# A change to a kernel

A Trainium2 kernel in raw Bass. Each change is traced through the code before it is run; then its result is given, and at the end why.

## The inputs

From the reference program:

~~~python
D_MODEL = 1024
BATCH = 1
SEQ = 512
DEPTH = 2
N_MIXERS = 2
N_MLA = (DEPTH + 1) // 2
N_HGRN = DEPTH // 2
MLA_HEADS = 8
MLA_Q_LORA = 512
MLA_KV_LORA = 256
MLA_NOPE = 128
MLA_ROPE = 64
MLA_V = 128
ROPE_BASE = 10000.0
ATTN_BLOCK = 128
HGRN_HEADS = 8
HGRN_DK = D_MODEL // HGRN_HEADS
HGRN_DV = D_MODEL // HGRN_HEADS
HGRN_CHUNK = 32
D_FF = 4 * D_MODEL
EPS = 1e-6
CHUNK = 64
Q_BLOCK = 128
A_HEADS = 8
A_LAT = 128
IDX_HEADS = 8
IDX_DIM = 64
TOPK_MAX = 256
A_Q_COLS = A_HEADS * A_LAT
A_IN_COLS = A_Q_COLS + A_LAT + IDX_HEADS * IDX_DIM + IDX_DIM + IDX_HEADS
B_HEADS = D_MODEL // 256
B_DK = D_MODEL // B_HEADS
B_DV = 2 * B_DK
B_IN_COLS = 2 * D_MODEL + 2 * (B_HEADS * B_DV)
D_FF_2 = 2816
CONV_W = 3
N_A = (DEPTH + N_MIXERS - 1) // N_MIXERS
N_B = DEPTH // N_MIXERS
_drawn_inputs = setup_inputs
def setup_inputs(seed=0):
    out = dict(first_inputs(seed))
    for name, value in second_inputs(seed + 1).items():
        if name != "x":
            out[name + "_2"] = value
    return out
def setup_inputs(seed=0):
    import zlib
    import numpy as np
    out = dict(_drawn_inputs(seed))
    spreads = {}
    factors = {'hgrn_lb_logits': 7.977,
     'norm_mix_g_2': 3.666,
     'norm_ffn_g_2': 5.184,
     'a_q_g_2': 8.0,
     'a_k_g_2': 8.0,
     'a_iq_g_2': 8.0,
     'a_ik_g_2': 8.0,
     'b_out_g_2': 8.0,
     'f_conv_b_2': 8.0}
    for name, (base, spread) in spreads.items():
        noise = np.random.default_rng([zlib.crc32(name.encode()), seed]).standard_normal(out[name].shape)
        drawn = base * np.exp(spread * noise) if base else spread * noise
        out[name] = __import__('jax').numpy.asarray(drawn.astype(out[name].dtype))
    for name, factor in factors.items():
        out[name] = (out[name] * factor).astype(out[name].dtype)
    return out
~~~

## The kernel

This version passes the check below. Parts that the changes do not touch are left out, as marked.

~~~python
from contextlib import ExitStack
import numpy as np
import concourse.bass as bass
from concourse import mybir
F32 = mybir.dt.float32
F32R = mybir.dt.float32r
I32 = mybir.dt.int32
ALU = mybir.AluOpType
ACT = mybir.ActivationFunctionType
P = 128
T = 512
TB = T // P
# ... lines 13 to 15 left out
SLAB = 2048
# ... lines 17 to 68 left out
    def __init__(self, sem, per=1, credit=0):
        self.sem, self.per, self.credit = sem, per, credit
    def at(self, j, i=0):
        return self.sem, i * self.per + (j + 1 + self.credit)
# ... lines 73 to 76 left out
class Stage:
    SEVEN = False
    def __init__(self, before, turns, slabs):
        self.turns, self.slabs, self.before = turns, slabs, before
# ... lines 81 to 88 left out
        self.first, at = [], 0
        self.loaded_at = []
        for q, s in enumerate(slabs):
            self.first.append(at)
# ... lines 93 to 108 left out
    def raw_free(self, q, i=0):
        if q >= 2:
            return i * self.per + self.base + self.first[q - 1]
# ... lines 112 to 124 left out
    def at(self, p, h):
        return self.UPS + 2 * p + h
# ... lines 127 to 138 left out
def turns_from(eng, n, body):
# ... lines 140 to 142 left out
    elif n > 2:
        with eng.Fori(1, n) as i:
            body(i, False)
def program(nc, x, positions, norm_gains, mla_w_in, mla_q_norm, mla_kv_norm, mla_w_uq, mla_w_ukv, mla_w_o, hgrn_w_in,
# ... lines 147 to 149 left out
    with ExitStack() as ctx:
# ... lines 151 to 163 left out
        def tile(t, c, width=T):
            return t[:, bass.ds(c * width, width)]
        raw = [sb(f"raw{r}", SLAB) for r in range(2)]
# ... lines 167 to 170 left out
        g_hi, g_lo = sb("g_hi", DC * T, F32R), sb("g_lo", DC * T, F32R)
# ... lines 172 to 198 left out
        HALF = T // 2
        KS = DC // 2
        def over(name, width, at, dt=F32R):
            return nc.alloc_sbuf_tensor_at(name, [P, width], dt, offset=at)
        s12_hi, s12_lo = over("s12_hi", KS * T, ret_at + 4 * 2 * T), over("s12_lo", KS * T, F_at + 4 * 6 * T)
        s4_hi, s4_lo = over("s4_hi", KS * HALF, ret_at), over("s4_lo", KS * HALF, F_at + 4 * 10 * T)
        chain = F[:, 2 * T:6 * T]
        by_token = F[:, 12 * T:20 * T]
        kept = [tile(acc, k) for k in range(KS)]
        s12, s4 = [tile(acc, KS + k) for k in range(2)], tile(acc, KS + 2)[:, 0:HALF]
        second_square = [tile(acc, KS + 3), log_ms]
# ... lines 210 to 215 left out
        at = 0
# ... lines 217 to 240 left out
        row_tiles = [(tile(F, 6 * TB + k, P), n, c0) for k, (n, c0) in
                     enumerate([(VEC - NORMS, NORMS), (16, 128), (88, CONV0), (88, CONV0 + 88), (88, CONV0 + 176),
# ... lines 243 to 297 left out
        SEVENS = FF // D - 1
        def mlp_stages(l):
# ... lines 300 to 302 left out
            def quarter(t, k, n):
                return down[:, t * DC + k * KS:t * DC + (k + 1) * KS, n * T:(n + 1) * T]
            sevens = []
            for t in range(SEVENS):
                quarters = [Slab(KS, units, lambda i, t=t, n=n: [(0, T, quarter(t, 1, n))], across=True) for n, units in ((0, 14), (1, 0))]
# ... lines 308 to 329 left out
        def ffn_stages(l):
            up = kpn(f_w_up_2[l])
            def blocks(n, first, size):
                pairs = [Slab(DC, 2, lambda i, j=j: [(0, P, up[:, :, bass.ds(i * D + (first + j) * P, P)]),
                                                     (P, P, up[:, :, bass.ds(i * D + FF2 + (first + j) * P, P)])])
                         for j in range(size)]
                if l == 1 and first:
                    down = kpn(f_w_down_2[l])
                    return stage(n, pairs + [Slab(kc, kc // 2, lambda i, k=first + k, kc=kc, c=c: [(0, T, down[:, k:k + kc, c:c + T])],
                                                  across=True) for c in (0, T) for k, kc in ((0, 4), (4, size - 4))])
                return stage(n, pairs + [plain(f_w_down_2[l], k0=lambda i: i * DC + first, kc=size,
# ... lines 341 to 374 left out
        def seven_raw(st, p):
            return chain if p in IN_CHAIN else raw[st.slot(5 if p in IN_SECOND else 4)]
# ... lines 377 to 387 left out
        def raw_view(slot, s):
            if s.across:
                return raw[slot][:, 0:s.kc * T].rearrange("p (k n) -> p k n", k=s.kc)
            return raw[slot][:, 0:s.kc * s.units * P].rearrange("p (k n) -> p k n", k=s.kc)
# ... lines 392 to 409 left out
        class Norm:
# ... lines 411 to 431 left out
            def sum_tokens(self, pe, c, column, groups):
# ... lines 433 to 436 left out
                for t in range(0, T, 32):
                    k, there = column(t // P), slice(t % P, t % P + 32)
# ... lines 439 to 493 left out
        class RoundedSum(Norm):
# ... lines 495 to 511 left out
            def round(self, act, i):
                act.wait_ge(sq_used.sem, i * self.per + self.base + 3)
                act.copy(self.high, self.total).then_inc(self.high_ready.sem, 1)
            def rest(self, dve, i):
                dve.wait_ge(*self.high_ready.at(0, i))
                dve.tensor_tensor(self.low, self.total, self.high.bitcast(F32), ALU.subtract).then_inc(self.low_ready.sem, 1)
# ... lines 518 to 528 left out
        class Split:
# ... lines 530 to 536 left out
            def round(self, act, dst, c, i=0):
                act.wait_ge(*self.whole.at(c, i))
                act.copy(dst, self.tiles[c % 2]).then_inc(self.high.sem, 1)
            def rest(self, dve, dst, hi, c, i=0):
                dve.wait_ge(*self.high.at(c, i))
                dve.tensor_tensor(dst, self.tiles[c % 2], hi.bitcast(F32), ALU.subtract).then_inc(self.low.sem, 1)
# ... lines 543 to 546 left out
        def unit_chunk(pe, st, j, k, kc, hi, lo, k0=0, used=None, begun=False):
            r = st.bank(j)
            w = slice(k * P, k * P + P)
# ... lines 550 to 555 left out
            elif used:
                last.then_inc(used.sem, 1)
        def unit(pe, st, j, kc, hi, lo, i=0, k0=0, ready=None):
# ... lines 559 to 563 left out
        def units_together(pe, st, js, pre, i):
            for j in js:
                open_unit(pe, st, j, i)
            for k in range(DC):
                w = slice(k * P, k * P + P)
# ... lines 569 to 589 left out
        def arrived(eng, st, j, i=0):
# ... lines 591 to 594 left out
        def emptied(eng, st, j, i=0):
            eng.wait_ge(bank_free[st.bank(j)], st.uses(j, i) + 1)
        FIRST, SECOND, BOTH = slice(0, T // 2), slice(T // 2, T), slice(0, T)
# ... lines 598 to 600 left out
        class LateNorm:
# ... lines 602 to 612 left out
            def low_piece(self, dve, n):
                c, there = PIECES[n]
                dve.wait_ge(*self.high.at(n))
                dve.scalar_tensor_tensor(tile(a_lo, c)[:, there], tile(hT, c)[:, there], self.column(c),
                                         tile(a_hi, c)[:, there].bitcast(F32), ALU.mult, ALU.subtract).then_inc(self.low.sem, 1)
# ... lines 618 to 630 left out
            def rest(self, dve, c, src=lambda c: tile(hT, c)):
                dve.wait_ge(*self.high.at(c))
                dve.scalar_tensor_tensor(tile(a_lo, c), src(c), self.column(c), tile(a_hi, c).bitcast(F32),
                                         ALU.mult, ALU.subtract).then_inc(self.low.sem, 1)
# ... lines 635 to 646 left out
        class PostNorm:
# ... lines 648 to 654 left out
            def dve(self, dve, then=None):
                dve.wait_ge(*self.norm.ready())
                for c in range(DC + 1):
                    if c < DC:
                        if c:
                            dve.wait_ge(*self.added.at(c - 1))
                        dve.scalar_tensor_tensor(self.scaled_in, tile(acc, c), gain("norm", self.gain_at + c), self.rstd,
                                                 ALU.mult, ALU.mult).then_inc(self.scaled.sem, 1)
                        dve.wait_ge(*self.scaled.at(c))
                        dve.tensor_tensor(tile(hT, c), tile(hT, c), self.scaled_in, ALU.add).then_inc(self.added.sem, 1)
                    if c >= 1 and then:
                        then.rest(dve, c - 1)
        def nth_a11(k):
            return 2 * k
        def nth_s3(k):
            return 2 * k + 1
        def nth_raw(k):
            return 2 * KS + 3 * k
        def nth_s12(k):
            return 2 * KS + 3 * k + 1
        def nth_s4(k):
            return 2 * KS + 3 * k + 2
        def nth_sum3(k):
            return k
        def nth_sum2(k):
            return KS + 3 * k + 1
        def nth_sum4(k):
            return KS + 3 * k + 2
        class MlpPostNorm:
            def __init__(self, gain_at, total, st):
                self.norm, self.total, self.gain_at = AddedNorm(DC, total), total, gain_at
                self.st, self.turn = st, st.turns - 1
# ... lines 687 to 690 left out
                self.first_sum, self.first_log, self.first_rstd = (shared(f"first_{n}") for n in ("sum", "log", "rstd"))
# ... lines 692 to 697 left out
            def last_units(self, pe, turn_sums):
                st, i = self.st, self.turn
                def half(j, there, k):
                    o, r, w = self.product_bank(j, there), st.bank(j), slice(k * P, k * P + P)
                    xh, xl = tile(g_hi, k)[:, there], tile(g_lo, k)[:, there]
# ... lines 703 to 717 left out
                for k in range(DC):
                    if k == DC - 2:
                        pe.wait_ge(log_ready.sem, self.norm.gbase)
                        pe.wait_ge(*self.totals.at(1))
                        pe.matmul(self.first_bank[:, FIRST], ones[:], self.total[:, FIRST], start=True,
                                  stop=True).then_inc(self.first_sum.sem, 1)
# ... lines 724 to 729 left out
            def next_units(self, pe, st, pre):
                js = (0, 1, 2)
                def high(n, js):
                    c, there = PIECES[n]
                    w = slice(c * P, c * P + P)
# ... lines 735 to 740 left out
                def low(n, js):
                    c, there = PIECES[n]
                    w = slice(c * P, c * P + P)
# ... lines 744 to 771 left out
            def act(self, act, then):
# ... lines 773 to 781 left out
                act.wait_ge(*self.first_sum.at(0))
# ... lines 783 to 845 left out
        class Attention:
# ... lines 847 to 865 left out
            def pe(self, pe, i, score, values):
                for s in range(self.n + 4):
# ... lines 868 to 870 left out
                    if 0 <= t < self.n:
                        pe.wait_ge(*self.normed.at(t, i))
                        for kb in range(t % TB + 1):
                            k = slice(kb * P, kb * P + P)
# ... lines 875 to 887 left out
            def dve(self, dve, i, bias, out_lo, out_hi):
                for s in range(self.n + 6):
                    if s < self.n:
                        w, r = self.keys(s), slice(s % RING, s % RING + 1)
# ... lines 892 to 900 left out
                    if 0 <= t < self.n:
                        w, r = self.keys(t), slice(t % RING, t % RING + 1)
# ... lines 903 to 908 left out
                    if s >= 6 and s - 6 == hh * TB + TB - 1:
                        dve.wait_ge(*self.out_hi.at(hh, i))
                        dve.tensor_tensor(out_lo(hh), self.o_bank(hh, i)[:], out_hi(hh).bitcast(F32),
                                          ALU.subtract).then_inc(self.out_lo.sem, 1)
            def act(self, act, i, out_hi):
                for s in range(self.n + 5):
                    t = s - 3
                    if 0 <= t < self.n:
                        w = self.keys(t)
                        act.wait_ge(*self.turned.at(t, i))
                        act.copy(self.pt[t % 2][:, 0:w], self.t_bank(t, i)[:, 0:w]).then_inc(self.turned_out.sem, 1)
                    if s < self.n:
                        w, r = self.keys(s), slice(s % RING, s % RING + 1)
# ... lines 922 to 927 left out
                    if s >= 5 and s - 5 == hh * TB + TB - 1:
                        act.wait_ge(*self.out.at(hh, i))
                        act.copy(out_hi(hh), self.o_bank(hh, i)[:]).then_inc(self.out_hi.sem, 1)
# ... lines 931 to 956 left out
        class Mlp:
            def __init__(self, l):
# ... lines 959 to 963 left out
                self.x_sums = shared("mlp_x_sums", 4 * KS, SEVENS)
                self.x_high, self.x_low = (shared(f"mlp_x_{k}", 5 * KS, SEVENS) for k in ("high", "low"))
# ... lines 966 to 968 left out
            LEFT, RIGHT = slice(0, HALF), slice(HALF, T)
            def rows(self, p, k, b):
                at = b * P
                if p in (0, 1, 5, 6):
                    at += (k if p in (0, 5) else KS + k) * T + (HALF if p in (5, 6) else 0)
                    return g_hi[:, at:at + P], g_lo[:, at:at + P]
                if p in (2, 4):
                    at += k * T + (HALF if p == 4 else 0)
                    return s12_hi[:, at:at + P], s12_lo[:, at:at + P]
                at += k * HALF
                return s4_hi[:, at:at + P], s4_lo[:, at:at + P]
            def rows_ready(self, p, k):
                return (nth_a11 if p == 0 else nth_s3 if p == 5 else nth_raw if p in (1, 6) else nth_s4 if p == 3 else nth_s12)(k)
            def sum_bank(self, st, p, b):
                if p in (0, 4, 5):
                    return psum[st.bank(st.at(0, b))]
                if p == 1:
                    return psum[st.bank(st.at(1, b))]
                return aux[b if p == 6 else 2 + b]
            def seven_pe(self, pe, st, t):
                for p in range(st.PRODUCTS):
                    for b in range(2):
                        if p in (0, 1):
# ... lines 992 to 997 left out
                        for k in range(KS):
                            if b == 0:
                                if k == 0:
                                    pe.wait_ge(*w_low_at(st, p))
                                if k == KS // 2:
                                    pe.wait_ge(lo_split, st.split(p))
                                pe.wait_ge(*self.x_low.at(self.rows_ready(p, k) if p < 2 else 5 * KS - 1, t))
                            r, w = st.place(p, k // 2), slice(k % 2 * T, k % 2 * T + T)
# ... lines 1006 to 1008 left out
                            last = pe.matmul(o[:], xh, w_lo[r][:, w], start=False, stop=k == KS - 1, skip_group_check=True)
                        last.then_inc(unit_done, 1)
            def pe(self, pe):
                for t, st in enumerate(self.sevens):
# ... lines 1013 to 1021 left out
                for m in range(DC - 2):
# ... lines 1023 to 1026 left out
                    for k in range(DC):
                        if m == 0:
                            pe.wait_ge(*self.split.low.at(k))
                        unit_chunk(pe, st, DC + m, k, DC, g_hi, g_lo, begun=True)
# ... lines 1031 to 1033 left out
                for b in range(there.start // P, there.stop // P):
                    at = b * D + m * P
                    pe.matmul(o[:, b * P:b * P + P], by_token[:, at:at + P], ident[:], start=b == there.start // P, stop=False,
                              is_transpose=True, skip_group_check=True)
            def act(self, act, h_at, then, to):
                self.pre.act(act, h_at)
                def weights(st, p, h):
                    r = st.place(p, h)
# ... lines 1042 to 1067 stand in the diff
                for j in range(DC):
                    emptied(act, self.st, j)
                    self.split.free(act, j)
                    act.activation(self.square[j % 2], self.relu[j % 2], ACT.Square).then_inc(self.split.whole.sem, 1)
                    act.wait_ge(*self.split.whole.at(j))
                    act.copy(tile(g_hi, j), self.square[j % 2]).then_inc(self.split.high.sem, 1)
                for c in range(DC - 2):
                    emptied(act, self.st, DC + c)
# ... lines 1076 to 1078 left out
            def dve(self, dve, then):
                self.pre.adds(dve)
                dve.wait_ge(*self.pre.norm.ready())
                def relu(st, j):
                    bank = arrived(dve, st, j)
                    dve.scalar_tensor_tensor(self.relu[j % 2], bank[:], 0.0, rstd, ALU.max, ALU.mult).then_inc(*taken(st, j))
                def weights(st, p):
                    r = st.place(p, 0)
                    dve.wait_ge(*w_high_at(st, p, 0))
                    dve.tensor_tensor(w_lo[r][:], seven_raw(st, p)[:, 0:2 * T], w_hi[r][:].bitcast(F32),
                                      ALU.subtract).then_inc(w_low, 1)
                def first_rows(t, k):
                    z = kept[k]
                    dve.wait_ge(*self.x_high.at(nth_a11(k), t))
                    dve.tensor_tensor(tile(g_lo, k)[:, self.LEFT], z[:, self.LEFT], tile(g_hi, k)[:, self.LEFT].bitcast(F32),
                                      ALU.subtract).then_inc(self.x_low.sem, 1)
# ... lines 1095 to 1103 stand in the diff
                    dve.tensor_tensor(s[:, self.LEFT], x[:, self.RIGHT], z[:, self.RIGHT], ALU.subtract).then_inc(self.x_sums.sem, 1)
                    dve.scalar_tensor_tensor(s[:, self.RIGHT], z[:, self.LEFT], -1.0, x[:, self.RIGHT], ALU.mult,
                                             ALU.subtract).then_inc(self.x_sums.sem, 1)
                    dve.wait_ge(*self.x_sums.at(nth_sum2(k), t))
                    dve.scalar_tensor_tensor(s4, x[:, self.LEFT], -1.0, s[:, self.RIGHT], ALU.mult,
                                             ALU.subtract).then_inc(self.x_sums.sem, 1)
                    dve.wait_ge(*self.x_high.at(nth_raw(k), t))
                    dve.tensor_tensor(tile(g_lo, j), x, tile(g_hi, j).bitcast(F32), ALU.subtract).then_inc(self.x_low.sem, 1)
                    dve.wait_ge(*self.x_high.at(nth_s12(k), t))
                    dve.tensor_tensor(tile(s12_lo, k), s, tile(s12_hi, k).bitcast(F32), ALU.subtract).then_inc(self.x_low.sem, 1)
                    dve.wait_ge(*self.x_high.at(nth_s4(k), t))
                    dve.tensor_tensor(tile(s4_lo, k, HALF), s4, tile(s4_hi, k, HALF).bitcast(F32),
                                      ALU.subtract).then_inc(self.x_low.sem, 1)
                def add(st, p, b, to, first=False, flip=False):
                    bank = self.sum_bank(st, p, b)
                    if first:
                        return dve.tensor_copy(to, bank[:])
                    if flip:
                        return dve.scalar_tensor_tensor(to, to, -1.0, bank[:], ALU.mult, ALU.subtract)
                    return dve.tensor_tensor(to, bank[:], to, ALU.add)
                def block_of(b, n):
                    return by_token[:, b * D + n * T:b * D + n * T + T]
                def sums(st, t, p):
                    first, final = t == 0, t == SEVENS - 1
                    for b in range(2):
                        dve.wait_ge(unit_done, st.done(st.at(p, b)))
                        alpha = bank_free[st.bank(st.at(0, b))]
                        if p == 0:
                            add(st, p, b, block_of(b, 0), first).then_inc(alpha, 1)
                        elif p == 1:
                            dve.wait_ge(alpha, st.uses(st.at(0, b)) + 1)
                            add(st, p, b, block_of(b, 0)).then_inc(bank_free[st.bank(st.at(1, b))], 3)
                        elif p == 2:
                            add(st, p, b, block_of(2 + b, 1), first).then_inc(sums_taken, 1)
                        elif p == 3:
                            add(st, p, b, block_of(b, 1), first).then_inc(sums_taken, 1)
                        elif p == 4:
                            dve.wait_ge(*taken_sums(st, 2 + b))
                            add(st, p, b, block_of(b, 1), flip=final).then_inc(alpha, 1)
                        elif p == 5:
                            add(st, p, b, block_of(2 + b, 0), first).then_inc(sums_taken, 1)
                            add(st, p, b, block_of(2 + b, 1), flip=final).then_inc(alpha, 2)
                        else:
                            dve.wait_ge(*taken_sums(st, 4 + b))
                            add(st, p, b, block_of(2 + b, 0)).then_inc(sums_taken, 1)
# ... lines 1149 to 1160 stand in the diff
                            weights(st, p + 2)
                st = self.st
                for j in range(DC + 1):
                    if j < DC:
                        relu(st, j)
                    if j >= 1:
                        dve.wait_ge(*self.split.high.at(j - 1))
                        dve.tensor_tensor(tile(g_lo, j - 1), self.square[(j - 1) % 2],
                                          tile(g_hi, j - 1).bitcast(F32), ALU.subtract).then_inc(self.split.low.sem, 1)
# ... lines 1170 to 1175 left out
        class OutProj:
# ... lines 1177 to 1192 left out
            def act(self, act):
                for m in range(DC):
                    bank = arrived(act, self.st, m)
                    self.post.norm.square(act, bank[:], m)
                    act.copy(tile(acc, m), bank[:]).then_inc(*taken(self.st, m))
# ... lines 1198 to 1233 left out
        out_hg = OutProj(st_hg_o, g_hi, g_lo, post_hg)
# ... lines 1235 to 1268 left out
        class Ffn:
            def __init__(self, l):
# ... lines 1271 to 1275 left out
                for k, (st, first, size) in enumerate(st_ffn[l]):
                    self.parts.append((st, first, size, Split(size, st.turns), shared("ffn_tap2", 2 * size, st.turns),
# ... lines 1278 to 1280 left out
            def by_token(self, first):
                return self.l == 1 and first > 0
# ... lines 1283 to 1290 left out
            def down_by_token(self, pe, st, size, split):
# ... lines 1292 to 1294 left out
                for n in range(2):
                    for b in range(TB):
                        if n == 0:
                            emptied(pe, st, 2 * size - RING + b)
                        elif b == 0:
# ... lines 1300 to 1304 left out
                    for u in range(size // 2):
# ... lines 1306 to 1308 left out
                        def products(b, k):
                            w = slice(k * T, k * T + T)
                            xh, xl = (tile(g, 2 * u + k)[:, b * P:b * P + P] for g in (g_hi, g_lo))
# ... lines 1312 to 1317 left out
                            elif k == 1 and last:
# ... lines 1319 to 1331 left out
            def pe(self, pe):
                for st, first, size, split, *_ in self.parts:
                    def block(i, start):
                        start = start and first == 0
# ... lines 1336 to 1341 left out
                        if self.by_token(first):
                            self.down_by_token(pe, st, size, split)
                            return
                        unit_pair(pe, st, 2 * size, size, g_hi, g_lo, i, lambda c: split.low.at(c, i))
                        for m in range(2, DC):
                            unit(pe, st, 2 * size + m, size, g_hi, g_lo, i)
                    turns_from(pe, st.turns, block)
            def act(self, act, h_at):
                self.pre.act(act, h_at)
                l = self.l
                for st, first, size, split, tap2, tap1, tap0, silu in self.parts:
                    def block(i):
                        for j in range(size):
                            for s in range(2):
                                c = i * DC + first + j + s * FF2C
# ... lines 1357 to 1364 left out
                            act.copy(tile(g_hi, j), self.x[1][j % 2]).then_inc(split.high.sem, 1)
                        if self.by_token(first):
                            for n in range(2):
                                for b in range(n, TB, n + 1):
                                    bank = self.out_arrived(act, st, size, n, b)
                                    act.copy(acc[:, bass.ds(b * D + n * T, T)], bank[:]).then_inc(act_out.sem, 1)
                    turns(act, st.turns, block)
            def dve(self, dve, then=None):
                dve.wait_ge(*self.pre.norm.ready())
                l = self.l
                for st, first, size, split, tap2, tap1, tap0, silu in self.parts:
                    def block(i):
                        def rest(j):
                            dve.wait_ge(*split.high.at(j, i))
                            dve.tensor_tensor(tile(g_lo, j), self.x[1][j % 2], tile(g_hi, j).bitcast(F32),
                                              ALU.subtract).then_inc(split.low.sem, 1)
                        for j in range(size):
                            for s in range(2):
# ... lines 1383 to 1387 left out
                                for k in (1, 0):
                                    back = 2 - k
                                    dve.wait_ge(*(tap2 if k else tap1).at(n, i))
                                    dve.scalar_tensor_tensor(
                                        u[:, back:T], x[:, 0:T - back], conv_col(l, k, i * DC + first + j + s * FF2C),
# ... lines 1393 to 1398 left out
                        if self.by_token(first):
# ... lines 1400 to 1403 left out
                        for m in range(DC):
# ... lines 1405 to 1407 left out
                            if first and then and m >= 1:
# ... lines 1409 to 1419 left out
        ret_v_hi, ret_v_lo = ([tile(g, RV + b) for b in range(ret_wide)] for g in (g_hi, g_lo))
        ret_v_last = tile(F, 13)
        ret_s_hi, ret_s_lo = ([tile(g, b) for b in range(ret_wide)] for g in (g_hi, g_lo))
# ... lines 1423 to 1434 left out
        n_ret = RoundedSum(RET_HEADS, RET_DV, ret_squares, tile(g_hi, RV - 1), tile(g_lo, RV - 1), ret_one)
# ... lines 1436 to 1441 left out
        def _(sp):
            sp.dma_start(acc[:].rearrange("p (t d) -> p t d", t=TB),
                         x.rearrange("a (t p) d -> p (a t) d", p=P)).then_inc(x_in, 16)
            def row_parts():
                for dst, src in row_loads:
                    sp.dma_start(dst, src).then_inc(rows_in, 16)
# ... lines 1448 to 1455 left out
            def first_quarter(st):
# ... lines 1457 to 1461 left out
                sp.dma_start(chain.rearrange("p (k n) -> p k n", k=KS), st.quarter(0, 0)).then_inc(chain_in, 16)
            for st in stages:
                def load(i):
                    for q, s in enumerate(st.slabs):
# ... lines 1466 to 1476 left out
                        elif st.slab_base + q >= 2:
# ... lines 1478 to 1492 left out
        def _(pool):
# ... lines 1494 to 1510 left out
            def q_refine(g):
                s = slice(g * DSA_COLS, (g + 1) * DSA_COLS)
# ... lines 1513 to 1518 left out
                pool.tensor_tensor(q_work[:, s], three.to_broadcast([P, DSA_COLS]), q_work[:, s],
                                   ALU.subtract).then_inc(q_step.sem, 1)
# ... lines 1521 to 1526 left out
                pool.tensor_tensor(q_rstd_neg[:, s], zero.to_broadcast([P, DSA_COLS]), q_rstds[:, s],
                                   ALU.subtract).then_inc(rstd_ready.sem, 1)
            def seven_low(st, p):
                r = st.place(p, 1)
                pool.wait_ge(*w_high_at(st, p, 1))
                for n, passed in ((0, hi_split), (1, lo_split)):
                    w = slice(n * T, (n + 1) * T)
                    pool.tensor_tensor(w_lo[r][:, w], seven_raw(st, p)[:, 2 * T + n * T:2 * T + (n + 1) * T],
                                       w_hi[r][:, w].bitcast(F32), ALU.subtract).then_inc(passed, 2)
# ... lines 1536 to 1558 left out
            for st in stages:
                def split(i):
                    for q, s in enumerate(st.slabs):
# ... lines 1562 to 1566 left out
                        for m in range(s.units):
                            j = st.first[q] + m
# ... lines 1569 to 1573 left out
                            elif halves_apart:
                                pool.wait_ge(*first_halves.at(0))
                            elif st.base + j >= RING:
# ... lines 1577 to 1579 left out
                            if s.across:
                                src = raw[st.slot(q)][:, m * DC * P:(m + 1) * DC * P].rearrange("p (k n) -> p k n", k=DC)
# ... lines 1582 to 1586 left out
                            if n:
                                first = pool.tensor_scalar(hi[:, 0:n], src[:, 0:n], 1.0, 0.0, ALU.mult, ALU.add)
                            if halves_apart:
                                first.then_inc(half_high.sem, 1)
                                pool.wait_ge(*half_high.at(j if begins else 2))
                                half = pool.tensor_tensor(lo[:, 0:n], src[:, 0:n], hi[:, 0:n].bitcast(F32), ALU.subtract)
# ... lines 1593 to 1598 left out
                            if n and not halves_apart:
                                pool.tensor_tensor(lo[:, 0:n], src[:, 0:n], hi[:, 0:n].bitcast(F32), ALU.subtract)
                            pool.tensor_tensor(lo[:, n:], src[:, n:], hi[:, n:].bitcast(F32),
                                               ALU.subtract).then_inc(lo_split, 1)
# ... lines 1603 to 1612 left out
        def _(act):
# ... lines 1614 to 1619 left out
            def sine(k, dst, src):
                act.wait_ge(*angle_ready.at(k))
                act.activation(dst, src, ACT.Sin).then_inc(sin_ready.sem, 1)
# ... lines 1623 to 1645 left out
            def mla_heads(st, i):
                def copied(j, dst):
                    bank = arrived(act, st, j)
                    act.copy(dst, bank[:]).then_inc(*taken(st, j))
                for j, dst in ((0, qn[0]), (1, qn[1]), (KEYS[0], kn[0]), (KEYS[1], kn[1]), (PAIR, qn[2]), (PAIR + 1, qn[3])):
                    copied(j, dst)
                for b in range(TB - 1):
                    act.wait_ge(*mla_v_done.at(b, i))
                    act.copy(vtok[b], aux[b][:])
                arrived(act, st, VALUES)
                act.copy(vtok[TB - 1], aux[TB - 1][:]).then_inc(*taken(st, VALUES))
# ... lines 1657 to 1659 left out
            for t, st in enumerate(st_mla):
# ... lines 1661 to 1678 left out
            def hg_turned(i):
                act.wait_ge(*hg_v_turned.at(0, i))
                act.copy(hg_v, aux[2][:]).then_inc(hg_v_ready.sem, 1)
                act.wait_ge(*hg_k_turned.at(0, i))
                act.copy(hg_kT, aux[1][:]).then_inc(hg_kT_ready.sem, 1)
            def hg_normed(i):
                act.wait_ge(*hg_o.at(0, i))
                for g in range(TB):
                    s = slice(g * P, g * P + P)
# ... lines 1688 to 1694 left out
                for g in range(TB):
                    s = slice(g * P, g * P + P)
# ... lines 1697 to 1723 left out
            def rel_relu(r):
# ... lines 1725 to 1727 left out
                elif r >= 4:
# ... lines 1729 to 1752 left out
            act.copy(wi_tok[:], wi_cols).then_inc(wi_ready.sem, 1)
# ... lines 1754 to 1770 left out
            def q_root(g):
                s = slice(g * DSA_COLS, (g + 1) * DSA_COLS)
# ... lines 1773 to 1782 left out
            def q_take(q):
# ... lines 1784 to 1787 left out
                act.copy(tile(acc, q), bank[:]).then_inc(*taken(st_dsa, Q0 + q))
            for h in range(IDX_HEADS):
                rel_relu(IDX_HEADS + h)
                rel_scale(IDX_HEADS + h)
                if h == 4:
                    act.wait_ge(*c_turned.at(0))
                    act.copy(dsa_c, aux[2][:]).then_inc(c_ready.sem, 1)
# ... lines 1795 to 1813 left out
            def ret_head(st, i, h, last):
# ... lines 1815 to 1819 left out
                def scores_high(b):
                    w = T - b * P
                    act.wait_ge(*ret_s_ready.at(b, h))
                    act.copy(ret_s_hi[b][:, 0:w], ret_s[b][:, 0:w]).then_inc(ret_s_high.sem, 1)
# ... lines 1824 to 1831 left out
                for m in range(RV):
                    act.wait_ge(*ret_o.at(m, h))
                    n_ret.square(act, aux[2 + m % 2][:], m, h)
                    act.copy(ret_raw[m], aux[2 + m % 2][:]).then_inc(ret_raw_ready.sem, 1)
# ... lines 1836 to 1848 left out
        def _(dve):
# ... lines 1850 to 1873 left out
            for n, part in enumerate(TWO_PI):
                step(dve.scalar_tensor_tensor(reduced, cycles, -part, reduced if n else angle, ALU.mult, ALU.add))
            for k, (rows_t, n, c0) in enumerate(row_tiles):
# ... lines 1877 to 1894 left out
            dve.tensor_tensor(z[2], l1, z[0], ALU.subtract).then_inc(setup_lb_diff[0], 1)
# ... lines 1896 to 1917 left out
            def rotate(st, j, dst, done):
# ... lines 1919 to 1926 left out
                dve.tensor_tensor(dst, tmp[0], tmp[1], ALU.add).then_inc(done.sem, 1)
# ... lines 1928 to 1956 left out
            def hg_take(j, dst, i):
                bank = arrived(dve, st_hg, j, i)
                dve.tensor_tensor(dst, bank[:], hg_factor, ALU.mult).then_inc(*taken(st_hg, j))
            def hg_before(i):
# ... lines 1961 to 1972 left out
                dve.tensor_tensor(by_chunk(hg_d), by_chunk(hg_b), chunk_col(hg_b, HG_CHUNK // 2),
                                  ALU.subtract).then_inc(hg_d_ready.sem, 1)
                dve.tensor_tensor(by_chunk(hg_d2), chunk_col(hg_b, HG_CHUNK - 1), by_chunk(hg_b),
                                  ALU.subtract).then_inc(hg_d2_ready.sem, 1)
# ... lines 1977 to 2026 left out
            def dsa_take(g, dst):
                bank = arrived(dve, st_dsa, g)
                dve.tensor_tensor(dst, bank[:], dsa_factor, ALU.mult).then_inc(*taken(st_dsa, g))
# ... lines 2030 to 2086 left out
            def ret_rotate(st, j, i, h):
                s_ret.free(dve, 0, h)
                for s, dst in ((0, ret_q), (1, ret_k)):
# ... lines 2090 to 2093 left out
                    dve.tensor_tensor(dst[0], p0[:], ret_cos[:], ALU.mult).then_inc(ret_part.sem, 1)
                    dve.tensor_tensor(tmp[0], p1[:], ret_sin[:], ALU.mult).then_inc(ret_part.sem, 1)
                    dve.tensor_tensor(tmp[1], p0[:], ret_sin[:], ALU.mult).then_inc(*taken(st, u0))
                    dve.tensor_tensor(dst[1], p1[:], ret_cos[:], ALU.mult).then_inc(*taken(st, u1))
                    dve.wait_ge(*ret_part.at(2 * s + 1, h))
                    dve.tensor_tensor(dst[0], dst[0], tmp[0], ALU.subtract).then_inc(ret_qk_ready.sem, 1)
                    emptied(dve, st, u1, i)
                    dve.tensor_tensor(dst[1], tmp[1], dst[1], ALU.add).then_inc(ret_qk_ready.sem, 1)
            def ret_head(st, i, h, last):
                def take(j, dst):
                    bank = arrived(dve, st, j, i)
                    dve.tensor_tensor(dst, bank[:], ret_factor[:], ALU.mult).then_inc(*taken(st, j))
# ... lines 2106 to 2110 left out
                def scores_low(b):
                    w = T - b * P
                    dve.wait_ge(*ret_s_high.at(b, h))
                    dve.tensor_tensor(ret_s_lo[b][:, 0:w], ret_s[b][:, 0:w], ret_s_hi[b][:, 0:w].bitcast(F32),
                                      ALU.subtract).then_inc(ret_s_low.sem, 1)
                for b in range(ret_wide):
                    dve.wait_ge(*ret_v_high.at(b, h))
                    dve.scalar_tensor_tensor(ret_v_lo[b], psum[st.bank(b)][:], ret_cols[:, b:b + 1], ret_v_hi[b].bitcast(F32),
                                             ALU.mult, ALU.subtract).then_inc(*taken(st, b))
# ... lines 2120 to 2583 left out
~~~

## The check

Each version is built for the chip and then run in the instruction-level simulator with its race detector on. The run must end, and the outputs must be finite and agree with the reference within bounds. A version can fail by a data race, a semaphore race, a deadlock, NaN or inf, wrong values, a read of memory that it has not written, or a refusal by the build. The simulator fills memory that was never written with NaN and refuses most reads of bytes that still belong to an earlier tile. The race detector takes semaphore waits and drains, with what follows from them, as order. Queue order serves between TensorE's matmuls and transposes, except in the row-tile case below; on another engine it does not order a compute instruction's write after an earlier compute instruction's read, whatever the distance. It also counts as data races, when nothing orders them, two engines on one PSUM bank and 32-partition quadrant, reads included; two matmuls from different row tiles of one tiling mode into one bank and quadrant; and two Pool instructions in which different Q7 cores both read or both write the same 16 partitions, the cores being counted from each operand's start partition. A wait on an engine's compute instruction covers its earlier compute instructions. Most reads of SBUF or PSUM bytes last written under another tensor's name are refused, padding included.

## Change 1, to the kernel above

~~~diff
--- before.py
+++ after.py
@@ -1042,26 +1042,31 @@
                     act.wait_ge(*seven_in(st, p, h))
                     act.wait_ge(unit_done, st.free(p, h))
                     act.copy(w_hi[r][:], seven_raw(st, p)[:, h * 2 * T:(h + 1) * 2 * T]).then_inc(w_high, 1)
+                def first_sum(t, k):
+                    act.wait_ge(*self.x_sums.at(nth_sum3(k), t))
+                    act.copy(tile(g_hi, k)[:, self.RIGHT], kept[k][:, self.LEFT]).then_inc(self.x_high.sem, 1)
+                def second_sums(t, k):
+                    act.wait_ge(*self.x_sums.at(nth_sum2(k), t))
+                    act.copy(tile(s12_hi, k), s12[k % 2]).then_inc(self.x_high.sem, 1)
+                    act.wait_ge(*self.x_sums.at(nth_sum4(k), t))
+                    act.copy(tile(s4_hi, k, HALF), s4).then_inc(self.x_high.sem, 1)
                 for t, st in enumerate(self.sevens):
                     for j in range(DC):
-                        k = j % KS
+                        first, dst = j < KS, kept[j] if j < KS else second_square[j % 2]
+                        if not first:
+                            weights(st, (j - KS) // 2, j % 2)
                         emptied(act, st, j)
                         if j >= KS + 2:
-                            act.wait_ge(*self.x_low.at(nth_s4(k - 2), t))
-                        dst = kept[j] if j < KS else second_square[j % 2]
+                            act.wait_ge(*self.x_low.at(nth_raw(j - KS - 2), t))
                         act.activation(dst, self.relu[j % 2], ACT.Square).then_inc(self.squared.sem, 1)
                         act.wait_ge(*self.squared.at(j, t))
-                        if j < KS:
-                            act.copy(tile(g_hi, j)[:, self.LEFT], kept[j][:, self.LEFT]).then_inc(self.x_high.sem, 1)
-                            act.wait_ge(*self.x_sums.at(nth_sum3(k), t))
-                            act.copy(tile(g_hi, j)[:, self.RIGHT], kept[j][:, self.LEFT]).then_inc(self.x_high.sem, 1)
-                        else:
-                            act.copy(tile(g_hi, j), dst).then_inc(self.x_high.sem, 1)
-                            act.wait_ge(*self.x_sums.at(nth_sum2(k), t))
-                            act.copy(tile(s12_hi, k), s12[k % 2]).then_inc(self.x_high.sem, 1)
-                            act.wait_ge(*self.x_sums.at(nth_sum4(k), t))
-                            act.copy(tile(s4_hi, k, HALF), s4).then_inc(self.x_high.sem, 1)
-                            weights(st, (j - KS) // 2, j % 2)
+                        there = self.LEFT if first else slice(0, T)
+                        act.copy(tile(g_hi, j)[:, there], dst[:, there]).then_inc(self.x_high.sem, 1)
+                        if 1 <= j <= KS:
+                            first_sum(t, j - 1)
+                        elif j > KS:
+                            second_sums(t, j - 1 - KS)
+                    second_sums(t, KS - 1)
                     for p in range(2, st.PRODUCTS):
                         for h in range(2):
                             weights(st, p, h)
@@ -1095,9 +1100,10 @@
                     dve.wait_ge(*self.x_low.at(nth_a11(k), t))
                     dve.tensor_tensor(z[:, self.LEFT], z[:, self.LEFT], z[:, self.RIGHT],
                                       ALU.subtract).then_inc(self.x_sums.sem, 1)
+                def first_sum(t, k):
                     dve.wait_ge(*self.x_high.at(nth_s3(k), t))
-                    dve.tensor_tensor(tile(g_lo, k)[:, self.RIGHT], z[:, self.LEFT], tile(g_hi, k)[:, self.RIGHT].bitcast(F32),
-                                      ALU.subtract).then_inc(self.x_low.sem, 1)
+                    dve.tensor_tensor(tile(g_lo, k)[:, self.RIGHT], kept[k][:, self.LEFT],
+                                      tile(g_hi, k)[:, self.RIGHT].bitcast(F32), ALU.subtract).then_inc(self.x_low.sem, 1)
                 def second_rows(t, k):
                     j, z, x, s = KS + k, kept[k], second_square[k % 2], s12[k % 2]
                     dve.wait_ge(*self.squared.at(j, t))
@@ -1149,12 +1155,17 @@
                 for t, st in enumerate(self.sevens):
                     for j in range(DC):
                         relu(st, j)
-                        if j < KS:
-                            first_rows(t, j)
-                        else:
-                            second_rows(t, j - KS)
-                            if j % 2:
-                                weights(st, (j - KS) // 2)
+                        if j in (KS + 2, KS + 3):
+                            weights(st, j - KS - 2)
+                        if 1 <= j <= KS:
+                            first_rows(t, j - 1)
+                            if j >= 2:
+                                first_sum(t, j - 2)
+                        elif j > KS:
+                            if j == KS + 1:
+                                first_sum(t, KS - 1)
+                            second_rows(t, j - 1 - KS)
+                    second_rows(t, KS - 1)
                     for p in range(st.PRODUCTS):
                         sums(st, t, p)
                         if p + 2 < st.PRODUCTS:
~~~

### Trace

1. Diff by hunk.
 - ACT hunk: adds `first_sum(t, k)` (reads `kept[k]` LEFT, writes `g_hi` RIGHT, increments `x_high`) and `second_sums(t, k)` (writes `s12_hi`, `s4_hi`, increments `x_high` twice).
 - ACT loop: `weights` for chunks j >= KS moves ahead of `emptied`. The guard on `second_square` becomes `x_low.at(nth_raw(j - KS - 2))`. The sum copies move one chunk later, with `second_sums(t, KS - 1)` after the loop.
 - DVE hunk 2: the RIGHT part of `g_lo` leaves `first_rows` for its own `first_sum`.
 - DVE loop: `weights(st, 0)` and `weights(st, 1)` move to j = KS+2 and KS+3. `first_rows` lags `relu` by one chunk, `first_sum` by two, `second_rows` by one.
 - No hunk edits `nth_a11`, `nth_s3`, `nth_raw`, `nth_s12`, `nth_s4`, or `rows_ready`.

2. Constants. `DC` is D/P = 1024/128 = 8, and `KS = DC // 2` = 4. `at(j, i)` gives the wait value `i * self.per + (j + 1 + self.credit)`. `x_low` and `x_high` are built by `shared(f"mlp_x_{k}", 5 * KS, SEVENS)`, with 20 increments per turn. That matches 4 a11 + 4 s3 + 4 raw + 4 s12 + 4 s4 = 20. The body of `shared` is left out. The old order fits credit 0: a11(0) is increment 1, s3(0) is 2, a11(1) is 3, agreeing with `nth_a11(k) = 2 * k` and `nth_s3(k) = 2 * k + 1`.

3. ACT's new `x_high` order, turn t = 0.
 - j = 0: copy of `g_hi` tile 0 LEFT, count 1. `1 <= j` is false, so no sum.
 - j = 1: copy of tile 1 LEFT, count 2; then `first_sum(0, 0)` waits for `x_sums.at(nth_sum3(0))`, value 1, and its copy makes 3.
 - j = 2: tile 2 LEFT, count 4; then `first_sum(0, 1)` waits for `x_sums` 2.
 The issued order is a11(0), a11(1), s3(0), a11(2), s3(1), and so on. The numbering functions still say a11(0), s3(0), a11(1), s3(1). Question: do the waiting lines still name the increments they need?

4. DVE's new `x_low` order, turn 0.
 - j = 0: `relu(st, 0)` only.
 - j = 1: `relu(st, 1)`, then `first_rows(0, 0)`. It waits `x_high.at(0)` = 1, met by a11(0). It writes `g_lo` tile 0 LEFT, `x_low` 1. It waits `x_low.at(nth_a11(0))` = 1, met. It subtracts into `kept[0]` LEFT, `x_sums` 1.
 - j = 2: `relu(st, 2)`, then `first_rows(0, 1)`, and only after that returns `first_sum(0, 0)`, since `if j >= 2` follows `first_rows(t, j - 1)`.

5. Inside `first_rows(0, 1)`. The first line is `dve.wait_ge(*self.x_high.at(nth_a11(k), t))`, with nth_a11(1) = 2, so the value is 3. ACT reaches 3 after `first_sum(0, 0)`, which needs only `x_sums` 1 from step 4. This wait is met, merely later than needed. The LEFT subtraction then makes `x_low` 2.

6. The next line of the same function, kept as diff context, is `dve.wait_ge(*self.x_low.at(nth_a11(k), t))`. With k = 1 it asks for 2 + 1 = 3. DVE has made two increments: a11(0) and a11(1). In the old code the s3(0) subtraction stood in between, at the end of `first_rows(0, 0)`, and made the count 3 here. Now that increment lives in `first_sum(0, 0)`, which DVE issues after this wait. Question: can another engine raise `x_low`? The printed increments of `self.x_low.sem` are all on DVE (a11, s3, raw, s12, s4), and they use up the 20 per turn. A nonzero credit would not help: a credit that let this wait pass would also have to agree with the a11(0) wait and the PE waits in the passing code. DVE therefore waits for its own later instruction.

7. The rest of the ring. ACT at j = 2 can square chunk 2, because `relu(st, 2)` precedes `first_rows(0, 1)` on DVE. It copies tile 2 LEFT and then waits in `first_sum(0, 1)` for `x_sums` 2. That increment is the `z` LEFT subtraction behind the stuck DVE wait. PE in `seven_pe` needs `x_low.at(self.rows_ready(p, k))`; for p = 0, k = 1 that is 3, which is never reached either. No queue moves on from there.

8. Races before that point. `relu(st, 2)` overwrites `relu[0]`, last read by ACT's Square of chunk 0; DVE has waited `x_high` 1 in `first_rows(0, 0)`, and that copy follows `squared.at(0)`, so the read is ordered. ACT's `first_sum(0, 0)` reads `kept[0]` LEFT after `x_sums` 1, which covers DVE's write. `g_hi` tile 0 RIGHT is a different half from the one DVE has read. The places `self.relu` occupies are left out.

9. Further mismatches, never reached. DVE's `first_sum(0, 0)` waits `x_high.at(1)` = 2, which a11(1) meets before the RIGHT copy, so it would not order that read of `g_hi`. In the second half, ACT makes raw(0) increment 8 and s3(3) increment 9, while `nth_raw(0)` = 8 asks for 9. The moved `weights` calls and the new `nth_raw` guard also sit behind the hang. The new copies use operand kinds that ACT and DVE already take, in SBUF, so nothing there stops the build on operand grounds.

10. Weighing. The misnumbered `x_high` reads could race only after DVE passes the `x_low` wait of `first_rows(0, 1)`, which cannot happen on any schedule. The self-wait comes first and is certain: DVE asks for 3 with 2 made, and the third stands behind it in its own queue. The forecast is a hang in the first seven-product stage.

Verdict before the run: it deadlocks (chance of passing: 2 in 100).

### Result

The version deadlocked.

~~~text
DeadlockException: Deadlock detected!
simulate(): machine quiescent with 56 timeline(s) still parked — deadlock:
  core 0 I-1109: parked on SemWait { wait: SyncWait { sync_type: semaphore, id: 106, ant_name: Some("seven_w_low"), wait_mode: sem_ge_imm, wait_value: Some(1), wait_reg: None }, receive_overhead_ns: 8 }
  core 0 I-11527: parked on SemWait { wait: SyncWait { sync_type: semaphore, id: 113, ant_name: Some("bank_free0"), wait_mode: sem_ge_imm, wait_value: Some(11), wait_reg: None }, receive_overhead_ns: 29 }
~~~

## Trying a fix

Step 6 found the self-wait, and step 9 the wrong `x_high` numbers. With `first_rows(0, 1)` stuck, `weights(st, 0)` never raises `seven_w_low` to 1; `bank_free0` at 11 likely starves behind it. The list is cut. Repair: per-queue numbering, since ACT and DVE orders now differ.

~~~diff
--- before.py
+++ after.py
@@ -666,7 +666,15 @@
                         then.rest(dve, c - 1)
         def nth_a11(k):
-            return 2 * k
+            return max(2 * k - 1, 0)
         def nth_s3(k):
-            return 2 * k + 1
+            return min(2 * k + 2, 2 * KS - 1)
+        def nth_s3_high(k):
+            return 2 * k + 2
+        def nth_raw_high(k):
+            return 2 * KS + 3 * k - (2 if k else 1)
+        def nth_s12_high(k):
+            return min(2 * KS + 3 * k + 2, 5 * KS - 2)
+        def nth_s4_high(k):
+            return min(2 * KS + 3 * k + 3, 5 * KS - 1)
         def nth_raw(k):
             return 2 * KS + 3 * k
@@ -1102,5 +1110,5 @@
                                       ALU.subtract).then_inc(self.x_sums.sem, 1)
                 def first_sum(t, k):
-                    dve.wait_ge(*self.x_high.at(nth_s3(k), t))
+                    dve.wait_ge(*self.x_high.at(nth_s3_high(k), t))
                     dve.tensor_tensor(tile(g_lo, k)[:, self.RIGHT], kept[k][:, self.LEFT],
                                       tile(g_hi, k)[:, self.RIGHT].bitcast(F32), ALU.subtract).then_inc(self.x_low.sem, 1)
@@ -1114,9 +1122,9 @@
                     dve.scalar_tensor_tensor(s4, x[:, self.LEFT], -1.0, s[:, self.RIGHT], ALU.mult,
                                              ALU.subtract).then_inc(self.x_sums.sem, 1)
-                    dve.wait_ge(*self.x_high.at(nth_raw(k), t))
+                    dve.wait_ge(*self.x_high.at(nth_raw_high(k), t))
                     dve.tensor_tensor(tile(g_lo, j), x, tile(g_hi, j).bitcast(F32), ALU.subtract).then_inc(self.x_low.sem, 1)
-                    dve.wait_ge(*self.x_high.at(nth_s12(k), t))
+                    dve.wait_ge(*self.x_high.at(nth_s12_high(k), t))
                     dve.tensor_tensor(tile(s12_lo, k), s, tile(s12_hi, k).bitcast(F32), ALU.subtract).then_inc(self.x_low.sem, 1)
-                    dve.wait_ge(*self.x_high.at(nth_s4(k), t))
+                    dve.wait_ge(*self.x_high.at(nth_s4_high(k), t))
                     dve.tensor_tensor(tile(s4_lo, k, HALF), s4, tile(s4_hi, k, HALF).bitcast(F32),
                                       ALU.subtract).then_inc(self.x_low.sem, 1)
~~~

Counted from zero, both queues issue a11 at 0, 1, 3, 5. DVE issues s3 at 2, 4, 6, 7 and raw from 8 in threes; ACT issues s3 at 2, 4, 6, 8, raw at 7, 9, 12, 15, s12 at 10, 13, 16, 18 and s4 at 11, 14, 17, 19. Each wait now names its producer, and none stands behind itself. The risk is a left-out use of the old numbers, or a slot wait in the earlier `weights` calls. Chance of passing: 85 in 100.

The patched version passed the check.

The run confirms that the new position formulas and the four renamed DVE waits together pass the check; no run tested any hunk alone, and the patched version was not run on a chip. The patch cures the fault: every printed `x_high` and `x_low` wait on ACT and DVE, and PE's for p = 0 and 1, now asks for exactly its own increment. PE's waits for p from 2 on do not name their producer, as the text before the run has it of each wait: they ask for the turn's last increment, `5 * KS - 1`, as they did before. It gives up no overlap and no part of the change. "`bank_free0` at 11 likely starves behind it" is a guess at left-out lines.

## Why change 1 failed

The deciding rule is from the code: each wait value must be at least the position of its increment in the issued order, unless another wait or an explicit drain already gives that order, and must not count an increment that stands behind the wait, in its own queue or through another. Before the change both queues issued a11 and s3 of one k back to back, so one set of positions fitted both.

A chip would hang too (not run): the wait is a real instruction, and no printed increment elsewhere can satisfy it.

The trace in hindsight. The forecast was right. Step 6 decided it. Step 9 is incomplete on one read: of the wait for 2 in `first_sum(0, 0)` it says "it would not order that read of `g_hi`", which is true of that wait alone, but step 10 then counts the read among those that could race. `first_rows(0, 1)`, earlier in the same queue, has already waited `x_high` 3, which is s3(0), so the read is ordered. The numbers of its other case stand, but that wait, for 9 where raw(0) is increment 8, is only later than needed. Step 9 does not name the waits that are too low and that no earlier wait makes good. In `first_sum(0, 3)`, s3(3) is increment 9, while `nth_s3(3)` asks 8, which raw(0) meets. In `second_rows(0, 0)`, s12(0) is increment 11, while `nth_s12(0)` asks 10, which raw(1) meets. The patched version asks 9 and 11 there. The wait for s4(0) is also one too low, 11 where s4(0) is increment 12, and so are those for s12 and s4 of k = 1 and 2. Step 7 gives PE's `x_low` 3; in `seven_pe` a `w_low_at` wait stands ahead of it. The credit in left-out `shared` was a doubt; the results fit 0.

To carry over. When a change reorders increments on a counting semaphore whose waits use computed positions, list the new increment order per engine and recompute every wait value, starting with an engine's waits on its own increments.
